# A change to a kernel

A Trainium2 kernel in Tile. Each change is traced through the code before it is run; then its result is given, and at the end why.

## The inputs

From the reference program:

~~~python
D_MODEL = 1024
BATCH = 1
SEQ = 512
DEPTH = 2
ATT_HEADS = 8
ATT_KV_GROUPS = 2
ATT_HPG = ATT_HEADS // ATT_KV_GROUPS
HEAD_DIM = 64
D_ATT = ATT_HEADS * HEAD_DIM
D_KV = ATT_KV_GROUPS * HEAD_DIM
N_BRANCH = 3
CMP_LEN = 32
CMP_STRIDE = 16
CMP_HIDDEN = 256
SLC_BLOCK = 64
SLC_TOPN = 16
WINDOW = 512
Q_BLOCK = 128
SEL_FORCE = 1.0e4
REL_BUCKETS = 32
REL_MAX_DIST = 128
GMLP_GROUPS = 4
GMLP_GROUP_DIM = 64
D_GMLP = GMLP_GROUPS * GMLP_GROUP_DIM
GMLP_CHUNK = 128
SSM_HEADS = 4
SSM_HEAD_DIM = 64
D_SSM = SSM_HEADS * SSM_HEAD_DIM
SSM_GROUPS = 2
SSM_STATE = 128
SSM_CONV = 4
SSM_CHUNK = 256
D_XBC = D_SSM + 2 * SSM_GROUPS * SSM_STATE
D_MIX = D_ATT + D_GMLP + D_SSM
D_ATT_IN = D_ATT + 6 * D_KV + ATT_HEADS * N_BRANCH
D_GMLP_IN = 2 * D_GMLP
D_SSM_IN = D_SSM + D_XBC + SSM_HEADS
D_IN = D_ATT_IN + D_GMLP_IN + D_SSM_IN
D_FF = 2816
N_SUB = 3
ALPHA = (2 * DEPTH) ** 0.25
BETA = (8 * DEPTH) ** -0.25
LN_EPS = 1e-5
_first_inputs = first_inputs
D_MIX_2 = D_MODEL
def setup_inputs(seed=0):
    out = dict(first_inputs(seed))
    for name, value in second_inputs(seed + 1).items():
        if name != "x":
            out[name + "_2"] = value
    return out
def setup_inputs(seed=0):
    import zlib
    import numpy as np
    out = dict(_drawn_inputs(seed))
    spreads = {}
    factors = {'dn_norm_g_2': 5.558, 'sc_norm_g_2': 3.063, 'norm2_g_2': 2.956, 'final_norm_g_2': 2.863}
    for name, (base, spread) in spreads.items():
        noise = np.random.default_rng([zlib.crc32(name.encode()), seed]).standard_normal(out[name].shape)
        drawn = base * np.exp(spread * noise) if base else spread * noise
        out[name] = __import__('jax').numpy.asarray(drawn.astype(out[name].dtype))
    for name, factor in factors.items():
        out[name] = (out[name] * factor).astype(out[name].dtype)
    return out
~~~

## The kernel

This version passes the check below. Parts that the changes do not touch are left out, as marked.

~~~python
import itertools
from contextlib import ExitStack
import numpy as np
import concourse.bass as bass
import concourse.tile as tile
from concourse import mybir
from concourse.masks import make_identity, make_upper_triangular
F32 = mybir.dt.float32
F32R = mybir.dt.float32r
BF16 = mybir.dt.bfloat16
AF = mybir.ActivationFunctionType
ALU = mybir.AluOpType
# ... lines 13 to 15 left out
D = 1024
KC = D // 128
T = 512
NT = T // 128
DFF = 2816
NF = DFF // 128
DEPTH = 2
# ... lines 23 to 28 left out
def bucket_onehot():
# ... lines 30 to 32 left out
    b = np.where(d < 16, d, np.minimum(large, 31))
# ... lines 34 to 37 left out
class Net:
    def __init__(self, ctx, tc, A):
        self.tc, self.nc, self.A = tc, tc.nc, A
# ... lines 41 to 43 left out
        self.rawp = pool("rawp", 2)
        self.wsp = pool("wsp", 3)
        self.small = pool("small", 4)
        self.pg = pool("pg", 3, space=PSUM)
        self.pa = pool("pa", 5, space=PSUM)
# ... lines 49 to 54 left out
        self.ident = self.const.tile([128, 128], F32, name="ident")
        make_identity(nc, self.ident)
# ... lines 57 to 66 left out
    def gbank(self, name="g"):
        return self.pg.tile([128, 512], F32, tag="g", name=name)
    def abank(self, name="a"):
        return self.pa.tile([128, 512], F32, tag="a", name=name)
    def split(self, hi, lo, src, eng=None):
        self.last_copy = self.nc.scalar.copy(hi, src)
        self.last_rest = (eng or self.nc.vector).tensor_tensor(lo, src, hi.bitcast(F32), op=ALU.subtract)
    def rsqrt(self, out, var, eps, scale=1.0):
# ... lines 75 to 77 left out
        self.nc.gpsimd.tensor_scalar(t[:p, :n], var, scale, eps, op0=ALU.mult, op1=ALU.add)
# ... lines 79 to 84 left out
    def load_columns(self, pool, part):
        nc, A = self.nc, self.A
# ... lines 87 to 96 left out
        for g, names in enumerate(groups):
# ... lines 98 to 109 left out
            nc.tensor.transpose(ps[:, :r], rows[:r, :], self.ident[:r, :r])
# ... lines 111 to 114 left out
    def ada_init(self, pool):
        nc, A = self.nc, self.A
        rows = pool.tile([KC, 128], F32, name="crow")
        nc.scalar.dma_start(rows, A["c"].rearrange("o (k p) -> (o k) p", p=128))
        ps = self.abank("cps")
        nc.tensor.transpose(ps[:, :KC], rows, self.ident[:KC, :KC])
# ... lines 121 to 125 left out
        tag, bufs = self.adabuf
        raw = pool.tile([128, D], F32, tag=tag, name="adaraw", bufs=bufs)
# ... lines 128 to 130 left out
    def ada_all(self, items, pool):
        at = [(*i, kc) for i in items for kc in range(KC)]
        ahead = self.ada_load(*at[0], pool)
        for n, (l, s, kind, kc) in enumerate(at):
            raw, last = ahead, kc == KC - 1
            if n + 1 < len(at) and not (last and kind == 2):
# ... lines 137 to 143 left out
            if last:
# ... lines 145 to 148 left out
    def ada_vector(self, l, s, kind, acc, pool):
        nc, A = self.nc, self.A
# ... lines 151 to 153 left out
        else:
            w = 1.0 if s == 1 else 0.5
            gw = self.rows.tile([128, D], F32, tag="gw", name="gw", bufs=2)
# ... lines 157 to 162 left out
            for h in range(2):
# ... lines 164 to 167 left out
                nc.vector.scalar_tensor_tensor(gw[:, sl], ps, w, brow[:, sl], op0=ALU.mult, op1=ALU.add)
            self.mod[l, s, 2] = gw
    def mod_column(self, l, s, kind, acc):
        nc = self.nc
        ps = self.abank("adaps")
# ... lines 173 to 181 left out
        hi = self.base.tile([128, KC, T], F32R, tag="b", name="hThi")
        lo = self.base.tile([128, KC, T], F32R, tag="b", name="hTlo")
        return hi, lo
    def to_hT(self, hT, src, pair, scale, bias, pool):
        nc = self.nc
        hi, lo = hT
        t0 = pair * 256
        for k2 in range(KC // 2):
            ps = self.abank("tps")
            for j in range(2):
                kc = 2 * k2 + j
                for t in range(2):
                    nc.tensor.transpose(ps[:, j * 256 + t * 128:j * 256 + (t + 1) * 128],
                                        src(pair * 2 + t, kc), self.ident)
            h_hi = hi[:, 2 * k2:2 * k2 + 2, t0:t0 + 256]
            h_lo = lo[:, 2 * k2:2 * k2 + 2, t0:t0 + 256]
            if bias is not None:
                h32 = pool.tile([128, 2, 256], F32, tag="t2", name="h32", bufs=self.nt2)
                for j in range(2):
                    kc = 2 * k2 + j
                    p = ps[:, j * 256:(j + 1) * 256]
                    nc.scalar.activation(h_hi[:, j, :], p, AF.Identity, scale=scale[:, kc:kc + 1], bias=bias[:, kc:kc + 1])
                    nc.vector.tensor_scalar(h32[:, j, :], p, scale[:, kc:kc + 1], bias[:, kc:kc + 1], op0=ALU.mult, op1=ALU.add)
                eng = nc.gpsimd if k2 % 2 else nc.vector
                eng.tensor_tensor(h_lo, h32, h_hi.bitcast(F32), op=ALU.subtract)
            else:
                for j in range(2):
                    kc = 2 * k2 + j
                    p = ps[:, j * 256:(j + 1) * 256]
                    nc.scalar.activation(h_hi[:, j, :], p, AF.Copy, scale=scale[:, kc:kc + 1])
                    nc.vector.scalar_tensor_tensor(h_lo[:, j, :], p, scale[:, kc:kc + 1], h_hi[:, j, :].bitcast(F32),
                                                   op0=ALU.mult, op1=ALU.subtract)
    def raw_cols(self, w, c0, n):
        raw = self.rawp.tile([128, KC, n], F32, tag="raw", name="raw")
        self.nc.sync.dma_start(raw, w[:, c0:c0 + n].rearrange("(k p) n -> p k n", p=128))
        return raw
    def split_w(self, src, place=None, eng=None):
        shp = list(src.shape)
        if place is None:
            hi = self.wsp.tile(shp, F32R, tag="hi", name="whi")
            lo = self.wsp.tile(shp, F32R, tag="lo", name="wlo")
        else:
            hi, lo = place
        self.split(hi, lo, src, eng)
        return hi, lo
    def places(self, pool, tags):
        def place(k):
            tag, bufs = tags[k]
            return pool.tile([128, 512], F32R, tag=tag, name="wx", bufs=bufs)
        return place
    def gemm_T(self, ps, w, hT, m=128, ts=slice(0, T)):
        for kc in range(KC):
            self.mm3(ps[:, ts], w[0][:, kc, :m], w[1][:, kc, :m], hT[0][:, kc, ts], hT[1][:, kc, ts], kc == 0, kc == KC - 1)
    def gemm_T_first(self, jobs, hT):
# ... lines 236 to 244 stand in the diff
            raw = self.rawp.tile([128, 2, D], F32, tag="raw", name="raw2")
            nc.sync.dma_start(raw, w[c2 * 256:(c2 + 1) * 256, :].rearrange("(c p) n -> p c n", p=128))
            for j in range(2):
                c, n = 2 * c2 + j, 2 * n2 + j
                if gw is not None:
                    nc.vector.tensor_tensor(raw[:, j, :], raw[:, j, :], gw(), op=ALU.mult)
                k = 4 * (n - (nch - tail))
                if k >= 0:
                    hh = [self.split_w(raw[:, j, h * 512:(h + 1) * 512], [place(k + 2 * h), place(k + 2 * h + 1)]) for h in range(2)]
                    ww = [h[0] for h in hh], [h[1] for h in hh]
                else:
                    ww = [[a[:, 0:512], a[:, 512:1024]] for a in self.split_w(raw[:, j, :])]
                tag, bufs = gtags[n - nch + 2] if gtags and n >= nch - 2 else ("t2", self.nt2)
                ghi, glo = [pool.tile([128, T], F32R, tag=tag, name="g" + k, bufs=bufs) for k in ("hi", "lo")]
# ... lines 259 to 276 stand in the diff
        quarter = lambda t, k, n: t[:, 4 * k:4 * k + 4, 256 * n:256 * n + 256]
        ta = self.base.tile([128, 4, 4, 256], F32R, tag="b", name="ta")
        t = {"t1": (ta[:, 0], ta[:, 1]), "t2": (ta[:, 2], ta[:, 3])}
        for nm in ("t3", "t4"):
            t[nm] = tuple(pool.tile([128, 4, 256], F32R, tag="T", name=nm, bufs=4) for _ in range(2))
        for z in range(2):
            sl = slice(2 * z, 2 * z + 2)
            def b(k, n, eng):
                o = pool.tile([128, 2, 256], F32, tag="g", name="bq", bufs=NF)
                eng.tensor_tensor(o, *[quarter(x, k, n)[:, sl].bitcast(F32) for x in hT], op=ALU.add)
                return o
# ... lines 288 to 300 left out
        A = {(j, k): raw[:, 4 * k:4 * k + 4, 128 * j:128 * j + 128] for j in range(2) for k in range(2)}
# ... lines 302 to 325 left out
    def seven_products(self, loads, rhs, pool):
# ... lines 327 to 333 left out
        gens, slots = {}, {}
        def prepare(s):
            if 2 * s >= 7 * n:
                return
            hi = self.wsp.tile([128, 2, 4, 128], F32R, tag="hi", name="whi")
            lo = self.wsp.tile([128, 2, 4, 128], F32R, tag="lo", name="wlo")
            for j in range(2):
# ... lines 341 to 343 left out
                if m == 0:
                    load(i + 1)
                    gens[i] = self.seven(raws.pop(i), pool)
                    next(gens[i])
# ... lines 348 to 353 left out
        for k in range(7 * n):
# ... lines 355 to 358 left out
            ps = (self.abank if k % 2 else self.gbank)("s")[:, L]
            w, h = slots.pop(k), rhs[m]
# ... lines 361 to 365 left out
            elif m == 1:
                add(u1[:, L], pu[:, L])
            elif m == 2:
                add(pu[:, R], pu[:, L])
            elif m == 3:
                add(u2[:, R], pu[:, R])
            elif m == 4:
                add(u2[:, L], u2[:, R])
            elif m == 5:
                add(u2[:, R], u2[:, R])
                add(pu[:, R], pu[:, R])
            elif m == 6:
# ... lines 378 to 381 left out
    def ffn(self, hT, w1, w3, w2, pool, tick, finish, late, gw=None, gtags=(("sq", 4),) * 2):
        nc = self.nc
        g32 = []
# ... lines 385 to 389 left out
        jobs = [(self.gbank("p"), half(r, j, nc.gpsimd)) for r, j in ((r1, 0), (r1, 1), (r3, 0))]
# ... lines 391 to 395 left out
        for j in range(2):
# ... lines 397 to 401 left out
            else:
                p = self.gbank("p")
                self.gemm_T(p, w, hT)
            next(steps)
            g = gtile()
            nc.vector.tensor_tensor(g, s, p, op=ALU.mult)
            g32.append(g)
            tick(0)
        next(steps)
        for i, u in enumerate(steps):
# ... lines 412 to 415 left out
            else:
                for k in range(2):
                    g = gtile()
                    nc.gpsimd.tensor_tensor(g, s[k], u[k], op=ALU.mult)
                    g32.append(g)
            tick(0)
        n = itertools.count()
        self.adabuf = ("T", 4)
        def rows_tick():
            tick(1)
            if next(n) in (2, 3, 10, 11, 12, 13, 14):
                next(late, None)
        self.gemm_rows(lambda c: g32[c], NF, w2, rows_tick, pool, finish, self.places(pool, [("g", NF)] * 16), gw=gw, gtags=gtags, geng=nc.gpsimd)
    def ln_rows(self, l, s, tile_of):
        gb = []
        for nm in ("ln_g", "ln_b"):
            for h in range(2):
                r = tile_of()
                self.nc.sync.dma_start(r, self.A[nm][l, s:s + 1, h * 512:(h + 1) * 512].partition_broadcast(128))
                gb.append(r)
# ... lines 436 to 471 left out
    def mod_cols(self, l, s, prev):
        nc = self.nc
        sh, sc = self.mod[l, s, 0], self.mod[l, s, 1]
        if prev is None:
# ... lines 476 to 489 left out
        nc, A = self.nc, self.A
# ... lines 491 to 511 left out
    def gelu2(self, out, x, pool, w):
# ... lines 513 to 517 left out
        nc.scalar.activation(t, t, AF.Tanh, scale=GC0 * GC1)
# ... lines 519 to 536 left out
    def conv(self, ps, taps, bias, pool, name):
# ... lines 538 to 543 left out
        if bias is None:
            nc.scalar.activation(y, ps, AF.Copy, scale=taps[-1])
        else:
            nc.scalar.activation(y, ps, AF.Identity, scale=taps[-1], bias=bias)
# ... lines 548 to 551 left out
    def mixer1_consts(self, l):
        nc, A = self.nc, self.A
# ... lines 554 to 560 left out
        c["ng"] = mp.tile([128, 2], F32, name="m1ng")
        nc.vector.tensor_scalar(c["ng"], self.col("ssm_norm_g", l * 2, 2), 0.5, None, op0=ALU.mult)
# ... lines 563 to 585 left out
        raw = self.rawp.tile([128, KC, 256], F32, tag="raw", name="raw")
# ... lines 587 to 589 left out
    def whalf(self, raw, j, eng=None):
        return self.split_w(raw[:, :, j * 128:(j + 1) * 128], None, eng)
    def ftile(self, raw, j, hT, bank, eng=None):
        ps = bank()
        self.gemm_T(ps, self.whalf(raw, j, eng), hT)
        return ps
    def mixer1(self, l, hT, mp):
        nc, A = self.nc, self.A
        c = self.m1
        W = A["w_in"][l]
        oT = mp.tile([128, 8, T], F32, name="oT")
        rc, rk = self.fpair(W, (512, 640)), self.fpair(W, (768, 1024))
        jobs = [(self.gbank("p"), self.whalf(r, j, nc.gpsimd)) for r, j in ((rc, 0), (rc, 1), (rk, 0))]
        self.gemm_T_first(jobs, hT)
        blks = self.blocks(c, [jobs[0][0], jobs[1][0]], oT)
# ... lines 605 to 607 left out
        self.key_stack(kst, kall, 1, self.ftile(rk, 1, hT, self.gbank))
# ... lines 609 to 617 left out
        next(comp)
        for f in range(2):
            self.queries(qs, f, self.ftile(rq, f, hT, self.gbank), mp)
            next(comp)
# ... lines 622 to 625 left out
        fill = self.fillers1(l, W, hT, c, dts, oT, qs, mp)
        back = iter(())
        n = 0
        for g in range(2):
            for i in range(NT):
                st = {}
                for b in range(2):
                    front = self.att_front(g, i, b, st, qs, M, kst, kcst, mp)
                    alive = [front, back]
                    while alive:
                        alive = [a for a in alive if next(a, alive) is not alive]
# ... lines 637 to 639 left out
                    for _ in range(1 + n % 2):
                        next(fill, None)
                    n += 1
                    back = self.att_back(g, i, b, st, vtok, gate, vbd, oT, mp)
        for _ in back:
            pass
        for _ in fill:
            pass
        return oT
    def fillers1(self, l, W, hT, c, dts, oT, qs, mp):
        raw = self.fpair(W, (256, 384))
        for f in (2, 3):
            self.queries(qs, f, self.ftile(raw, f - 2, hT, self.gbank), mp)
            yield
        gm = self.gmlp(l, W, hT, c, self.gmlp_weights(l, mp), oT, mp)
        for _ in range(3):
            next(gm)
            yield
        for f in range(2):
            xbc = []
            r1 = self.fpair(W, (2072 + f * 128, 2328 + f * 128))
            for k in range(3):
                if k == 2:
                    r1 = self.fpair(W, (2584 + f * 128, 1816 + f * 128))
                ps = self.ftile(r1, k % 2, hT, self.gbank, self.nc.gpsimd)
# ... lines 665 to 668 left out
                xbc.append(o)
                yield
            ps = self.ftile(r1, 1, hT, self.gbank, self.nc.gpsimd)
            t = mp.tile([128, 512], F32, tag="t2", name="zt", bufs=self.nt2)
            nc = self.nc
            nc.scalar.activation(t, ps, AF.Tanh, scale=0.5)
            nc.vector.scalar_tensor_tensor(oT[:, 6 + f, :], t, 1.0, ps, op0=ALU.add, op1=ALU.mult)
            yield
            yield from self.ssm(l, f, c, dts, xbc, oT, mp)
# ... lines 678 to 688 left out
    def queries(self, qs, f, ps, mp):
        nc = self.nc
        for hh in range(2):
            q = mp.tile([128, T], F32R, tag="q", name="q", bufs=5)
            r, o = slice(hh * 64, hh * 64 + 64), slice(64 - hh * 64, 128 - hh * 64)
            nc.scalar.activation(q[r, :], ps[r, :], AF.Copy, scale=-0.125)
            nc.vector.scalar_tensor_tensor(q[o, :], ps[r, :], -0.125, q[r, :].bitcast(F32), op0=ALU.mult, op1=ALU.subtract)
            qs[2 * f + hh] = q
    def values(self, W, hT, mp):
        nc = self.nc
        vtok = mp.tile([128, NT, 284], F32, name="vtok")
        banks = [self.gbank("va") if t < 2 else self.abank("va") for t in range(NT)]
        for k0, n in ((0, 3), (3, 3), (6, 2)):
            raw = self.rawp.tile([128, n, 284], F32, tag="raw", name="rawv")
# ... lines 703 to 705 left out
            for k in range(n):
                for t in range(NT):
                    ts = slice(t * 128, (t + 1) * 128)
                    self.mm3(banks[t][:, :284], hT[0][:, k0 + k, ts], hT[1][:, k0 + k, ts], whi[:, k, :], wlo[:, k, :],
                             k0 + k == 0, k0 + k == KC - 1)
        for t in range(NT):
            nc.vector.tensor_copy(vtok[:, t, :], banks[t][:, :284])
        gate = mp.tile([128, NT, 24], F32, name="gate")
        nc.scalar.activation(gate, vtok[:, :, 256:280], AF.Tanh, scale=0.5)
        nc.vector.tensor_scalar(gate, gate, 0.5, 0.5, op0=ALU.mult, op1=ALU.add)
        return vtok, gate
    def blocks(self, c, banks, oT):
        nc = self.nc
        blks = oT[:, 0:4, :].rearrange("p a b -> p (a b)").rearrange("p (j l g n) -> p j l g n", j=2, l=16, g=2)
        nc.gpsimd.memset(blks[:, :, :, :, 31:32], 0.0)
        for j in range(2):
            for g in range(2):
                for r in range(2):
                    src = banks[j][g * 64:g * 64 + 64, :]
# ... lines 725 to 729 left out
    def compress(self, l, c, blks, kcst, vbd, mp):
        nc, A = self.nc, self.A
        for j in range(2):
            hps = self.abank("hid")
            for half in range(2):
                w1 = self.rawp.tile([128, 8, 256], F32, tag="raw", name="cw1")
# ... lines 736 to 746 left out
            for m in range(2):
                nc.tensor.transpose(ps[:, m * 64:(m + 1) * 64], hid[:, m * 128:(m + 1) * 128], self.ident[:64, :64])
            if j == 0:
# ... lines 750 to 754 left out
                nc.scalar.activation(kcst[0], p, AF.Copy, scale=0.5)
# ... lines 756 to 768 left out
    def att_front(self, g, i, b, st, qs, M, kst, kcst, mp):
        nc = self.nc
        w, ts = 128 * (i + 1), slice(i * 128, (i + 1) * 128)
# ... lines 772 to 778 left out
        for q in range(4):
            h = 4 * g + q
            ps = self.abank("s")
            nc.tensor.matmul(ps[:, :w], qs[h][:, ts], hh[:, :w], start=True, stop=False)
            nc.tensor.matmul(ps[:, :w], qs[h][:, ts], ll[:, :w], start=False, stop=True)
# ... lines 784 to 786 left out
            nc.scalar.activation(p[:, :w], p[:, :w], AF.Exp, scale=-1.0, bias=nmin[:, 1 + b, q:q + 1],
                                 accum_out=den[:, 1 + b, q:q + 1])
            st[b].append(p)
            yield
        if b == 0:
            ps = self.abank("cs")
            for q in range(4):
                for k in range(2):
                    nc.tensor.matmul(ps[:, q * 32:(q + 1) * 32], qs[4 * g + q][:, ts], kcst[k][:, g * 32:(g + 1) * 32],
# ... lines 796 to 810 left out
    def att_back(self, g, i, b, st, vtok, gate, vbd, oT, mp):
# ... lines 812 to 828 left out
        def turned(j):
            pt = self.abank("pT")
            for q in range(4):
                nc.tensor.transpose(pt[:, q * 128:(q + 1) * 128], st[b][q][:, j * 128:(j + 1) * 128], self.ident)
# ... lines 833 to 835 left out
        if b == 0:
            pt = self.abank("pcT")
            nc.tensor.transpose(pt[:, :128], st["pc"].rearrange("p a b -> p (a b)"), self.ident)
# ... lines 839 to 853 left out
        if b == 1:
            nc.scalar.copy(oT[:, 2 * g:2 * g + 2, i * 128:(i + 1) * 128], og[:, :256].rearrange("p (a t) -> p a t", a=2))
    def gmlp_weights(self, l, mp):
# ... lines 857 to 859 left out
        ps = self.abank("wsps")
        for g in range(4):
            nc.tensor.transpose(ps[:, g * 128:(g + 1) * 128], ws[:, g, :], self.ident)
# ... lines 863 to 866 left out
    def gmlp(self, l, W, hT, c, wsT, oT, mp):
        nc, A = self.nc, self.A
# ... lines 869 to 872 left out
        banks = [self.gbank("gv") for t in range(2)]
        for k4 in range(2):
            raw = self.rawp.tile([128, 4, 256], F32, tag="raw", name="rawg")
            nc.sync.dma_start(raw, W[k4 * 512:(k4 + 1) * 512, 1560:1816].rearrange("(k p) n -> p k n", p=128))
            whi, wlo = self.split_w(raw)
            for k in range(4):
                kc = k4 * 4 + k
                for t in range(NT):
                    ts = slice(t * 128, (t + 1) * 128)
                    o = banks[t // 2][:, (t % 2) * 256:(t % 2) * 256 + 256]
                    mm = nc.tensor.matmul
                    mm(o, hT[0][:, kc, ts], whi[:, k, :], start=kc == 0 and t % 2 == 0, stop=False)
                    mm(o, hT[0][:, kc, ts], wlo[:, k, :], start=False, stop=False)
                    mm(o, hT[1][:, kc, ts], whi[:, k, :], start=False, stop=kc == KC - 1 and t % 2 == 1)
            yield
        for t2 in range(2):
            self.gelu2(v2[t2].rearrange("p a b -> p (a b)"), banks[t2], mp, 512)
# ... lines 890 to 903 left out
        raw = self.fpair(W, (1304, 1432))
        for f in range(2):
            ps = self.ftile(raw, f, hT, self.gbank, self.nc.gpsimd)
            self.gelu2(oT[:, 4 + f, :], ps, mp, 512)
            yield
        for f in range(2):
# ... lines 910 to 917 left out
            nc.vector.scalar_tensor_tensor(oT[:, 4 + f, :], s.rearrange("p a b -> p (a b)"), 0.5, oT[:, 4 + f, :], op0=ALU.mult, op1=ALU.mult)
# ... lines 919 to 923 left out
    def ssm_steps(self, c, vtok, mp):
# ... lines 925 to 933 left out
        ps = self.abank("aT")
        for t in range(NT):
            nc.tensor.transpose(ps[:4, t * 128:(t + 1) * 128], a[:, t, :], self.ident)
        aT = mp.tile([4, T], F32, tag="t2", name="aT", bufs=self.nt2)
        nc.vector.tensor_copy(aT, ps[:4, :])
        cs = mp.tile([4, 768], F32, name="cs")
        one = self.ones[:4, 0:1].to_broadcast([4, T])
        nc.vector.tensor_tensor_scan(cs[:, 0:512], one, aT, 0.0, op0=ALU.mult, op1=ALU.add)
        nc.vector.tensor_tensor_scan(cs[:, 512:768], one[:, :256], aT[:, 256:512], 0.0, op0=ALU.mult, op1=ALU.add)
        off = [0, 128, 512, 640]
        ps = self.abank("csT")
        for j in range(NT):
            nc.tensor.transpose(ps[:, j * 4:j * 4 + 4], cs[:, off[j]:off[j] + 128], self.ident[:4, :4])
        cc = mp.tile([128, NT, 4], F32, name="cc")
        nc.vector.tensor_scalar(cc, ps[:, :16].rearrange("p (a b) -> p a b", a=NT), -1.0, None, op0=ALU.mult)
        return dt, cs, cc
    def ssm(self, l, f, c, dts, xbc, oT, mp):
        nc = self.nc
        dt, cs, ncc = dts
        xs, B, C = xbc
        ps = self.abank("xT")
        for t in range(NT):
            nc.tensor.transpose(ps[:, t * 128:(t + 1) * 128], xs[:, t * 128:(t + 1) * 128], self.ident)
# ... lines 957 to 959 left out
        sc = []
        for j in range(NT):
# ... lines 962 to 968 left out
            sc.append(s)
        yield
        yps = self.abank("yT")
        for hh in range(2):
            h = 2 * f + hh
            sel = mp.tile([4, 128], F32, tag="sel", name="sel", bufs=2)
            nc.gpsimd.tensor_copy(sel, self.ident[:4, h:h + 1].to_broadcast([4, 128]))
            rb = [self.gbank("rb"), self.gbank("rb")]
            nc.tensor.matmul(rb[0], sel, cs[:, 0:512], start=True, stop=True)
            nc.tensor.matmul(rb[1][:, 0:256], sel, cs[:, 512:768], start=True, stop=True)
# ... lines 979 to 991 left out
        nc.gpsimd.tensor_tensor(g, g, oT[:, 6 + f, :], op=ALU.mult)
        r = self.row_bank(self.rms_cols(self.squares(g, mp), 0.25 / 128, LN_EPS), mp)
        nc.vector.scalar_tensor_tensor(oT[:, 6 + f, :], g, c["ng"][:, f:f + 1], r, op0=ALU.mult, op1=ALU.mult)
# ... lines 995 to 1001 left out
        ps = self.abank("ss")
# ... lines 1003 to 1007 left out
    def rms_cols(self, sq, scale, eps):
        r = self.small.tile([128, NT], F32, tag="rT", name="rT")
        self.rsqrt(r, self.sums_cols(sq), eps, scale)
        return r
    def row_bank(self, r, pool):
        nc = self.nc
        dg = pool.tile([128, NT, 128], F32, tag="t2", name="dg", bufs=self.nt2)
        nc.vector.tensor_tensor(dg, self.ident[:, None, :].to_broadcast([128, NT, 128]), r[:, :, None].to_broadcast([128, NT, 128]), op=ALU.mult)
        ps = self.abank("rowb")
# ... lines 1017 to 1023 left out
    def mixer2(self, l, hT, mp):
        nc, A = self.nc, self.A
        W = A["w_in_2"][l]
        oT = self.base.tile([128, 8, T], F32, tag="b", name="oT")
# ... lines 1028 to 1030 left out
        c["ng"] = mp.tile([128, 1], F32, name="ngc")
        nc.vector.tensor_scalar(c["ng"], self.col("dn_norm_g_2", l), 0.5, None, op0=ALU.mult)
# ... lines 1033 to 1041 left out
        first = [(self.gbank("p"), self.whalf(*next(fs), nc.gpsimd)) for _ in range(3)]
# ... lines 1043 to 1045 left out
        bank = lambda: ahead.pop(0) if ahead else self.ftile(*next(fs), hT, self.gbank)
        self.later = []
        fill = self.fillers2(l, W, hT, c, oT, mp)
        inv = iter(())
        for h in range(4):
            st = {}
            for k, _ in enumerate(self.delta_prep(h, st, c, oT, bank, mp)):
                next(inv, None)
                if h == 0 and k % 2 == 0:
                    next(fill)
            for _ in inv:
                pass
            inv = self.delta_solve(h, st, c, mp)
        for k, _ in enumerate(inv):
# ... lines 1060 to 1071 stand in the diff
        for f in range(4):
            cols += [2568 + f * 128, 3080 + f * 128, 2056 + f * 128]
        fs = self.stream(W, cols[:6])
        for f in range(2):
            yield from self.short_conv(l, f, fs, hT, oT, mp)
        yield from self.delta_gates(W, hT, c, mp)
        fs = self.stream(W, cols[6:])
        for f in range(2, 4):
            yield from self.short_conv(l, f, fs, hT, oT, mp)
    def delta_gates(self, W, hT, c, mp):
        nc = self.nc
        banks = [self.gbank("z") if t < 3 else self.abank("z") for t in range(NT)]
        for k4 in range(2):
            raw = self.rawp.tile([128, 4, 512], F32, tag="raw", name="rawz")
            nc.sync.dma_start(raw, W[k4 * 512:(k4 + 1) * 512, 1536:2048].rearrange("(k p) n -> p k n", p=128))
            for k2 in range(2):
                whi, wlo = self.split_w(raw[:, 2 * k2:2 * k2 + 2, :])
                for k in range(2):
                    kc = 4 * k4 + 2 * k2 + k
                    for t in range(NT):
                        ts = slice(t * 128, (t + 1) * 128)
                        self.mm3(banks[t], hT[0][:, kc, ts], hT[1][:, kc, ts], whi[:, k, :], wlo[:, k, :], kc == 0, kc == KC - 1)
# ... lines 1094 to 1096 left out
        for t in range(NT):
            th = mp.tile([128, T], F32, tag="t2", name="zt", bufs=self.nt2)
            nc.scalar.activation(th, banks[t], AF.Tanh, scale=0.5)
            z = mp.tile([128, T], F32, tag=("e", "kT")[t % 2], name="z", bufs=2)
            nc.vector.scalar_tensor_tensor(z, th, 1.0, banks[t], op0=ALU.add, op1=ALU.mult)
            c["z"].append(z)
        yield
    def decays(self, W, hT, c, mp):
        nc = self.nc
        raw = self.small.tile([128, KC, 8], F32, tag="rawba", name="rawba", bufs=1)
# ... lines 1107 to 1109 left out
        ps = self.abank("ba")
# ... lines 1111 to 1115 left out
        ps = self.abank("baps")
        for i in range(NT):
            nc.tensor.transpose(ps[:, i * 16:i * 16 + 16], baT[:, i * 128:(i + 1) * 128], self.ident[:16, :16])
# ... lines 1119 to 1127 left out
        nc.scalar.activation(beta, ba[:, :, 0:4], AF.Tanh, scale=0.5)
# ... lines 1129 to 1132 left out
        ps = self.abank("gcs")
# ... lines 1134 to 1137 left out
        for i in range(NT):
            nc.tensor.transpose(pr[:4, i * 128:(i + 1) * 128], G[:, i, :], self.ident)
# ... lines 1140 to 1142 left out
        nc.vector.tensor_copy(c["sel"], self.ident[:4, 0:4, None].to_broadcast([4, 4, 128]))
        nc.vector.tensor_tensor(flat(ed), flat(G), ps[:, 16:32], op=ALU.add)
        nc.scalar.activation(c["eG"], G, AF.Exp)
        nc.scalar.activation(ed, ed, AF.Exp, scale=-1.0)
        nc.scalar.activation(flat(c["egl"]), ps[:, 16:32], AF.Exp, scale=-1.0)
    def delta_prep(self, h, st, c, oT, bank, mp):
# ... lines 1149 to 1152 left out
        v4 = lambda ps: ps.rearrange("p (i c) -> p i c", i=NT)
        col = lambda nm: self.small.tile([128, NT], F32, tag=nm, name=nm, bufs=2)
        taps = lambda f: [c["cw"][:, t * 12 + f:t * 12 + f + 1] for t in range(4)]
        cs = [slice(i * 128, (i + 1) * 128) for i in range(NT)]
# ... lines 1157 to 1165 left out
        for i in range(NT):
            nc.scalar.activation(e[:, i, :], rg[:, cs[i]], AF.Relu, scale=-1.0, bias=G[:, i, h:h + 1])
        nc.scalar.activation(e, e, AF.Exp, scale=-1.0)
        eg = t2("eg")
        nc.scalar.activation(eg, rg, AF.Exp)
        ps = self.abank("ktok")
        for i in range(NT):
            nc.tensor.transpose(ps[:, cs[i]], kT[:, cs[i]], self.ident)
        yield
        ss, junk = col("kss"), t2("junk")
        for i in range(NT):
            nc.scalar.activation(junk[:, cs[i]], ps[:, cs[i]], AF.Square, accum_out=ss[:, i:i + 1])
# ... lines 1178 to 1183 left out
        nc.vector.tensor_tensor(kbg, v4(ps), bc4(cb), op=ALU.mult)
        nc.vector.tensor_tensor(c["kdec"][:, :, h, :], v4(ps), bc4(cd), op=ALU.mult)
# ... lines 1186 to 1189 left out
        qT = oT[:, h, :]
# ... lines 1191 to 1193 left out
        for i in range(NT):
            nc.tensor.matmul(kk[:, cs[i]], kT[:, cs[i]], kT[:, cs[i]], start=True, stop=True)
        at = t2("at", [128, NT, 128])
        nc.vector.tensor_tensor(at, v4(kk), e, op=ALU.mult)
        yield
        ps = self.abank("atT")
        for i in range(NT):
            nc.tensor.transpose(ps[:, cs[i]], at[:, i, :], self.ident)
        Al = st["Al"] = mp.tile([128, 2, NT, 64], F32, tag="Al", name="Al", bufs=2)
        for r, z, k in ((0, 0, 0), (1, 0, 1), (1, 1, 0)):
            r = slice(64 * r, 64 * r + 64)
            nc.vector.tensor_tensor(Al[r, z], v4(ps)[r, :, 64 * k:64 * k + 64], brk[r, :, None].to_broadcast([64, NT, 64]), op=ALU.mult)
        qk = self.abank("qk")
        for i in range(NT):
            nc.tensor.matmul(qk[:, cs[i]], kT[:, cs[i]], qT[:, cs[i]], start=True, stop=True)
        nc.vector.tensor_tensor(c["PT"][:, :, h, :], v4(qk), e, op=ALU.mult)
# ... lines 1210 to 1217 left out
        ps = self.abank("vtok")
        for i in range(NT):
            nc.tensor.transpose(ps[:, cs[i]], vT[:, cs[i]], self.ident)
        bv = st["bv"] = own("bv")
        nc.vector.tensor_tensor(bv, v4(ps), bc4(beta[:, :, h]), op=ALU.mult)
        yield
    def delta_solve(self, h, st, c, mp):
        nc = self.nc
        v4 = lambda ps: ps.rearrange("p (i c) -> p i c", i=NT)
        h4 = lambda ps: ps[:, :NT * 64].rearrange("p (i c) -> p i c", i=NT)
        own = lambda nm: mp.tile([128, NT, 64], F32, tag=nm, name=nm, bufs=2)
        cs = [slice(i * 128, (i + 1) * 128) for i in range(NT)]
        top, low = slice(0, 64), slice(64, 128)
        Al = st["Al"]
# ... lines 1232 to 1240 left out
        def turned(bank, x):
            for i in range(NT):
                nc.tensor.transpose(bank[top, cs[i]], x[:, i, :], self.ident)
            return bank[top].rearrange("p (i h c) -> p h i c", i=NT, h=2)
        mm = nc.tensor.matmul
        for lev in range(6):
            Ao = own("Ao")
            nc.gpsimd.tensor_tensor(Ao, Al[:, 0], self.lev[:, lev, None, :].to_broadcast([128, NT, 64]), op=ALU.mult)
# ... lines 1249 to 1268 left out
            else:
                for r, f in diag:
                    nc.vector.tensor_tensor(f, BT[r], t[r], op=ALU.subtract)
                for i in range(NT):
                    nc.tensor.transpose(q[top, i * 64:i * 64 + 64], full[top, i, 0:64], self.ident[top, top])
# ... lines 1274 to 1276 left out
        for i in range(NT):
            mm(p2[top, i * 64:i * 64 + 64], Al[low, 1, i, :], full[low, i, 64:128], start=True, stop=True)
# ... lines 1279 to 1285 left out
        yield
        BT = full
        ps = self.abank("wT")
        for i in range(1, NT):
            nc.tensor.matmul(ps[:, cs[i]], st["kbg"][:, i, :], BT[:, i, :], start=True, stop=True)
        nc.scalar.copy(c["wT"][:, 1:, h, :], v4(ps)[:, 1:])
        ps = self.abank("u0")
        for i in range(NT):
            nc.tensor.matmul(ps[:, cs[i]], BT[:, i, :], st["bv"][:, i, :], start=True, stop=True)
        nc.scalar.copy(c["u0"][:, :, h, :], v4(ps))
        yield
    def delta_scan(self, c, oT, mp):
# ... lines 1298 to 1304 stand in the diff
                vps = self.abank("vn")
                for h in range(4):
                    nc.tensor.matmul(hb(vps, h), c["wT"][:, i, h, :], S[:, h, :], start=True, stop=True)
                vn = mp.tile([128, 4, 128], F32, tag="vn", name="vn", bufs=1)
                nc.vector.tensor_tensor(vn, v4(vps), c["u0"][:, i], op=ALU.add)
            else:
                vn = c["u0"][:, 0]
            if i < NT - 1:
                sps = self.abank("S")
                for h in range(4):
                    nc.tensor.matmul(hb(sps, h), c["kdec"][:, i, h, :], vn[:, h, :], start=True, stop=True)
                Sn = mp.tile([128, 4, 128], F32, tag="S", name="S", bufs=2)
                if i:
                    nc.gpsimd.tensor_tensor(Sn, S, c["egl"][:, i, :, None].to_broadcast([128, 4, 128]), op=ALU.mult)
                    nc.vector.tensor_tensor(Sn, Sn, v4(sps), op=ALU.add)
                else:
                    nc.vector.tensor_copy(Sn, v4(sps))
            ops = self.abank("o")
            if i:
                for h in range(4):
                    nc.tensor.matmul(hb(ops, h), oT[:, h, cs], S[:, h, :], start=h == 0, stop=False)
            for h in range(4):
                nc.tensor.matmul(hb(ops, h), c["PT"][:, i, h, :], vn[:, h, :], start=not i and h == 0, stop=h == 3)
# ... lines 1328 to 1339 stand in the diff
        junk = mp.tile([128, 4, 128], F32, tag="t2", name="junk", bufs=self.nt2)
        for h in range(4):
            nc.scalar.activation(junk[:, h, :], o[:, h, :], AF.Square, accum_out=ss[:, h:h + 1])
        nc.vector.tensor_scalar(fq, c["rq"][:, i, :], 128.0 ** -0.5, None, op0=ALU.mult)
        nc.vector.tensor_tensor(ss, ss, fq, op=ALU.mult)
        nc.vector.tensor_tensor(ss, ss, fq, op=ALU.mult)
        self.rsqrt(rr, ss, EPS, 1.0 / 128)
        nc.vector.tensor_tensor(rr, rr, fq, op=ALU.mult)
        z = c["z"][i].rearrange("p (h d) -> p h d", h=4)
        nc.vector.tensor_tensor(z, z, rr[:, :, None].to_broadcast([128, 4, 128]), op=ALU.mult)
        nc.vector.tensor_tensor(z, z, o, op=ALU.mult)
        return z
    def short_conv(self, l, f, fs, hT, oT, mp):
        nc = self.nc
        t2 = lambda nm, shape=[128, 512]: mp.tile(shape, F32, tag="sc", name=nm, bufs=4)
        def product():
            ps = self.ftile(*next(fs), hT, self.gbank)
            if self.later:
                self.later.pop(0)()
# ... lines 1359 to 1367 left out
        nc.scalar.activation(y, xp[:, 0:T], AF.Copy, scale=tap[0])
# ... lines 1369 to 1376 left out
        def rows():
            nc.vector.scalar_tensor_tensor(oT[:, 4 + f, :], y, self.col("sc_norm_g_2", l * 4 + f), self.row_bank(st["r"], mp), op0=ALU.mult, op1=ALU.mult)
        self.later += [cols, rows]
        yield
    def load_levels(self, lev, pool):
# ... lines 1382 to 1384 left out
        self.nc.vector.tensor_tensor(self.id2, self.ident[:, 0:64], self.ident[:, 64:128], op=ALU.add)
    def spill(self, t):
        self.nc.sync.dma_start(self.xdram[t * 128:(t + 1) * 128, :], self.x[:, t, :])
    def reload(self, src=None):
        self.alloc_x()
        src = self.xdram if src is None else src
# ... lines 1391 to 1408 left out
        nc, A = self.nc, self.A
# ... lines 1410 to 1414 left out
        raw = [pool.tile([128, D], F32, name=f"aw{k}") for k in range(2 * KC)]
# ... lines 1416 to 1435 left out
    def finisher(self, src, cols, pool, post):
        st = {}
        def finish(t, bank):
# ... lines 1439 to 1447 left out
        return finish
    def gains(self, ls, pool, src=None):
        self.reload(src)
        if ls is None:
# ... lines 1452 to 1459 left out
    def block1(self, onehot):
        nc, A = self.nc, self.A
# ... lines 1462 to 1465 left out
        for l in range(DEPTH):
            for s in (0, 2):
                with self.phase(f"ffn{l}{s}", 6) as pool:
# ... lines 1469 to 1483 left out
                    steps.append(self.ada_all(items, pool))
# ... lines 1485 to 1489 left out
                    def tick(rows):
                        due[0] += 2 if rows else max(before, 12) / 22
                        while due[0] >= 1:
                            next(it, None)
                            due[0] -= 1
                    last = l + 1 == DEPTH and s == 2
                    new = {}
                    def post(t, bank):
                        if not last:
# ... lines 1499 to 1506 left out
                    if last:
                        fin = self.finisher(lambda t, kc: half(new[t], kc), lambda: (self.col("norm1_g_2", 0, KC), None), pool, post)
                    else:
                        fin = self.finisher(xrow, lambda: self.mod_cols(*((l, 1) if s == 0 else (l + 1, 0)), (l, s)), pool, post)
                    def finish(t, bank):
                        for _ in it:
                            pass
                        fin(t, bank)
                    self.ffn(self.hT, A["ffn_w1"][l, s // 2], A["ffn_w3"][l, s // 2], A["ffn_w2"][l, s // 2], pool,
                             tick, finish, late, gw=lambda: self.mod[l, s, 2],
                             gtags=[("T" if last else "sq", 4)] * 2)
                if s == 0:
                    with self.phase(f"mix{l}", 6) as pool:
                        oT = self.mixer1(l, self.hT, pool)
# ... lines 1521 to 1529 left out
                        fin = self.finisher(xrow, lambda: self.mod_cols(l, 2, (l, 1)), pool, post)
                        where = [("p", 8)] * 8 + [("pT", 2)] * 2 + [("xbc", 3)] * 3 + [("gv", 2)] * 2 + [("sc0", 1)]
                        self.gemm_rows(lambda k: oT[:, k, :], 8, A["w_out"][l], lambda: None, pool, fin, self.places(pool, where), order=[3, 0, 2, 1],
                                       gw=lambda: self.mod[l, 1, 2], gtags=[("q", 5), ("q", 5)])
# ... lines 1534 to 1536 left out
    def network(self, out, onehot, lev):
        nc, A = self.nc, self.A
        half = self.half
        with ExitStack() as ctx:
            self.rows = ctx.enter_context(self.tc.tile_pool(name="rows", bufs=2))
            self.mc = ctx.enter_context(self.tc.tile_pool(name="mc", bufs=1))
            self.block1(onehot)
        for l in range(DEPTH):
            with self.phase(f"mixb{l}", 8) as pool:
                self.load_levels(lev, pool)
                oT = self.mixer2(l, self.hT, pool)
                self.reload()
                new = {}
                def post(t, bank):
                    self.add_rows(t, bank)
                    self.spill(t)
                    new[t] = self.row_rms(t, self.row_tiles(pool, ("kbg", "bv")))
# ... lines 1554 to 1560 stand in the diff
                    fg = pool.tile([128, D], F32, name="fg")
                    nc.sync.dma_start(fg, A["final_norm_g_2"][None, :].partition_broadcast(128))
                new = {}
                def post(t, bank):
                    self.add_rows(t, bank)
                    if last:
                        r = self.small.tile([128, 1], F32, tag="rr1", name="rr1")
                        xt = self.x[:, t, :]
                        self.rms_stat(xt, self.junk(pool, "pu"), r)
                        for h in range(2):
                            sl = slice(h * 512, (h + 1) * 512)
                            nc.vector.scalar_tensor_tensor(xt[:, sl], xt[:, sl], r, fg[:, sl], op0=ALU.mult, op1=ALU.mult)
# ... lines 1573 to 1576 left out
                fin = post
                if not last:
                    fin = self.finisher(lambda t, kc: half(new[t], kc), lambda: (self.col("norm1_g_2", (l + 1) * KC, KC), None), pool, post)
                self.ffn(self.hT, A["ffn_w_gate_2"][l], A["ffn_w_up_2"][l], A["ffn_w_down_2"][l], pool, lambda rows: None, fin, self.gains(None, pool))
_INS = ['x', 'c', 'rel_bias', 'ada_w', 'ada_b', 'ln_g', 'ln_b', 'ffn_w1', 'ffn_w3', 'ffn_w2', 'w_in', 'w_out', 'cmp_pe',
        'cmp_w1', 'cmp_b1', 'cmp_w2', 'gmlp_ln_g', 'gmlp_ln_b', 'gmlp_ws', 'gmlp_bs', 'ssm_conv_w', 'ssm_conv_b',
        'ssm_dt_bias', 'ssm_a_log', 'ssm_d', 'ssm_norm_g', 'norm1_g_2', 'w_in_2', 'dn_conv_w_2', 'dn_a_log_2',
        'dn_dt_bias_2', 'dn_norm_g_2', 'sc_conv_w_2', 'sc_norm_g_2', 'w_out_2', 'norm2_g_2', 'ffn_w_gate_2',
# ... lines 1585 to 1589 left out
    arrays, A = {}, {}
# ... lines 1591 to 1595 left out
        A[name] = give(name, inputs[name])
# ... lines 1597 to 1603 left out
~~~

## The check

Each version is built for the chip and then run in the instruction-level simulator with its race detector on. The run must end, and the outputs must be finite and agree with the reference within bounds. A version can fail by a data race, a semaphore race, a deadlock, NaN or inf, wrong values, a read of memory that it has not written, or a refusal by the build. The simulator fills memory that was never written with NaN and refuses most reads of bytes that still belong to an earlier tile. Tile gives a tile its slot at its first write; tiles of one tag take their slots in the order in which the code first writes them, while other ready work may be reordered; a deadlock over slots is found when the kernel is built.

## Change 1, to the kernel above

~~~diff
--- before.py
+++ after.py
@@ -236,9 +236,12 @@
         for p in range(2):
             for ps, w in jobs:
                 self.gemm_T(ps, w, hT, ts=slice(p * 256, p * 256 + 256))
-    def gemm_rows(self, g32, nch, w, tick, pool, finish, place, order=None, gw=None, gtags=(), tail=4, geng=None):
-        nc = self.nc
-        banks = [[self.gbank("acc0") if t < 3 else self.abank("acc0"), self.abank("acc1")] for t in range(NT)]
+    def gemm_rows(self, g32, nch, w, tick, pool, finish, place, order=None, gw=None, gtags=(), tail=4, geng=None, between=None):
+        nc = self.nc
+        banks = [[self.gbank("acc0") if t < 3 else self.abank("acc0")] for t in range(NT)]
+        others = lambda: [b.append(self.abank("acc1")) for b in banks]
+        if between is None:
+            others()
         held = []
         order = order or list(range(nch // 2))
         for n2, c2 in enumerate(order):
@@ -259,18 +262,26 @@
                 with self.tc.issue_after(self.last_copy.ins):
                     self.split(ghi, glo, g32(c), geng)
                 held.append((n, ghi, glo, *ww))
-                if n < nch - tail:
+                if between is not None and n < 2:
+                    self._rows_mm(banks, held[n], range(NT), nch, (0,))
+                    if n == 1:
+                        between()
+                        others()
+                        for h in held:
+                            self._rows_mm(banks, h, range(NT), nch, (1,))
+                        held = []
+                elif n < nch - tail:
                     self._rows_mm(banks, held.pop(), range(NT), nch)
                 tick()
         for t in range(NT):
             for h in held:
                 self._rows_mm(banks, h, (t,), nch)
             finish(t, banks[t])
-    def _rows_mm(self, banks, held, ts, nch):
+    def _rows_mm(self, banks, held, ts, nch, hs=(0, 1)):
         c, ghi, glo, whi, wlo = held
         for t in ts:
             a, b = ghi[:, t * 128:(t + 1) * 128], glo[:, t * 128:(t + 1) * 128]
-            for h in range(2):
+            for h in hs:
                 self.mm3(banks[t][h], a, b, whi[h], wlo[h], c == 0, c == nch - 1)
     def half_sums(self, hT, pool):
         nc = self.nc
@@ -1060,12 +1071,9 @@
             if k % 2 == 0:
                 next(fill)
         for _ in self.delta_scan(c, oT, mp):
-            if next(fill, self) is self and self.later:
-                self.later.pop(0)()
+            next(fill, None)
         for _ in fill:
             pass
-        for k in self.later:
-            k()
         return oT
     def fillers2(self, l, W, hT, c, oT, mp):
         cols = []
@@ -1298,7 +1306,7 @@
         nc = self.nc
         hb = lambda t, h: t[:, h * 128:(h + 1) * 128]
         v4 = lambda ps: ps.rearrange("p (h c) -> p h c", h=4)
-        S = None
+        S = last = None
         for i in range(NT):
             cs = slice(i * 128, (i + 1) * 128)
             if i:
@@ -1328,12 +1336,15 @@
             o2 = self.delta_norm(i, v4(ops), c, mp)
             if i < NT - 1:
                 S = Sn
+            if last is not None:
+                last()
+            def last(o2=o2, cs=cs):
+                ps = self.abank("oT")
+                for h in range(4):
+                    nc.tensor.transpose(hb(ps, h), o2[:, h, :], self.ident)
+                nc.scalar.activation(oT[:, 0:4, cs], v4(ps), AF.Copy, scale=c["ng"])
             yield
-            ps = self.abank("oT")
-            for h in range(4):
-                nc.tensor.transpose(hb(ps, h), o2[:, h, :], self.ident)
-            nc.scalar.activation(oT[:, 0:4, cs], v4(ps), AF.Copy, scale=c["ng"])
-            yield
+        self.later.insert(0, last)
     def delta_norm(self, i, o, c, mp):
         nc = self.nc
         ss, fq, rr = [self.small.tile([128, 4], F32, tag=nm, name=nm, bufs=2) for nm in ("ss2", "fq", "rr")]
@@ -1554,7 +1565,7 @@
                 fin = self.finisher(lambda t, kc: half(new[t], kc), lambda: (self.col("norm2_g_2", l * KC, KC), None), pool, post)
                 where = [(t, 2) for t in ("B", "BT", "P", "Ao", "S", "kT") for _ in range(2)] + [("sc", 4)] * 4
                 self.gemm_rows(lambda k: oT[:, k, :], 8, A["w_out_2"][l], lambda: None, pool, fin, self.places(pool, where), order=[2, 0, 1, 3],
-                               gtags=[("e", 2), ("Al", 2)])
+                               gtags=[("e", 2), ("Al", 2)], between=lambda: [k() for k in self.later])
             with self.phase(f"ffnb{l}", 11) as pool:
                 last = l + 1 == DEPTH
                 if last:
~~~

### Trace

1. Hunks in order.
- `gemm_rows` gains `between`. The `acc0` banks are requested first, and the `acc1` banks come from `others()`, either at once or at n == 1.
- The inner loop gives n = 0, 1 a half-0 pass, then `between()`, `others()`, a half-1 pass and `held = []`. It touches PSUM tags `g`/`a` and tags `hi`, `lo`, `t2`.
- `_rows_mm` gains `hs`.
- `mixer2` no longer pops or drains `self.later` at its end.
- `delta_scan` has one yield per trip instead of two. The transposes and the copy into `oT` become `last`, called one trip late, and the final one goes into `self.later`.
- The `mixb` call passes `between=lambda: [k() for k in self.later]`.

2. Callers without `between` first. `others()` runs immediately and appends `acc1` to each of the four lists, so `banks[t][0]` and `banks[t][1]` exist as before. Only the request order changed. Tag `a` gets `acc0[3]` plus four `acc1`, five tiles in `pool("pa", 5, ...)`; tag `g` gets three of three. A slot is taken at the first write, and those writes still run t = 0..3, h = 0, 1. The first branch is skipped because `between is not None` is false.

3. `mixb` call by hand: nch 8, tail 4, order [2, 0, 1, 3].
- n = 0: c = 4, k = 4*(0-4) = -16, so the weights use `split_w` without a place, and `ww` holds two halves of each. `held[0]` goes through `_rows_mm(..., (0,))` into `banks[t][0]` with start flag true.
- n = 1: c = 5, `held[1]` exists, and half 0 accumulates. After `between()` and `others()`, half 1 runs for n = 0 with start true, then n = 1 with start false. Then `held = []`.
- n = 2: c = 0, the `elif` appends and pops one entry, both halves, start false.
- n = 4..7: k = 0, 4, 8, 12; entries are held and the tail loop ends with `c == nch - 1`, stop true.

Each half sees n = 0..7 once and starts once. The halves lie in separate 2 KiB banks, so the clearing of written-bits over a bank (the Trainium skill, PSUM page) does not cross from one half to the other.

4. Do n = 0, 1 read rows of `oT` that `between` has yet to write? They read `oT[:, 4, :]` and `oT[:, 5, :]`, whose writers are the `rows` closures of f = 0 and f = 1. Each `short_conv` takes three filters (`cols += [2568 + ..., 3080 + ..., 2056 + ...]`), and each `product()` pops one pending closure. f = 1 pops cols0, rows0; f = 2 pops cols1, rows1; f = 3 pops cols2, rows2. This takes three products per conv, as the three columns per f suggest. Only cols3 and rows3 remain, and rows3 writes `oT[:, 7, :]`, read at n = 7.

5. The insertion at index 0 could disturb that count. Suppose the scan ends before f = 2 runs its products: the list is [last, cols1, rows1], and three products empty it. Suppose the end falls after one product: [last, rows1], two products left, empty again. After two products: [last], one product left. The same counts hold for f = 3. So rows1 is always emitted before `mixer2` returns, and `for _ in fill: pass` exhausts the convs. The order cols before rows is kept, so `st["r"]` exists when rows reads it.

6. `last` for i = 3 writes `oT[:, 0:4, 384:512]`. The readers are c = 0..3, at n = 2..5, all emitted after `between()`. For i = 0..2, `last()` runs inside trips 1..3. Within trip i, `ops` reads `oT[:, h, cs]` (the queries) before the write to that same `cs`, and later trips read other columns. So no query is overwritten before its use. The default arguments `o2=o2, cs=cs` bind per trip, and the old `last` is called before the `def` rebinds the name.

7. Does `o2` survive? It is `c["z"][i]`: z0, z2 in tag `e`, z1, z3 in tag `kT`, two slots each. z3 is read in the final `last`. The next `kT` tiles come from `where` entries 10 and 11, at n = 6, and `e` from `gtags` at n = 6, both later than the reader in code order. The conv's `y` in tag `sc` is read by rows3, and `sc` places are k = 12..15, at n = 7. Nothing needs those slots earlier.

8. Is there a PSUM slot cycle at `between`? Tag `g` is full with `acc0[0..2]`. Printed closures use `abank`: "oT" in `last`, "ss" beside the column sums, "rowb" in `row_bank`. Tag `a` has `acc0[3]` held and four slots free. Each bank there is released by its reader, and the four `acc1` tiles are first written after them. No closure reads an `acc1`, so the waits run one way. The body of `cols` in `short_conv` is left out; a `gbank` there would block, but nothing printed shows one.

9. SBUF slots at the same moment: tags `hi` and `lo` hold two of three in `wsp`, and no printed closure line asks for those tags. Tag `t2` holds ghi, glo for two n, four tiles; the phase is opened with 8, apparently `nt2`. `row_bank` takes `dg`, and the squares may take some more. Four remain for short-lived tiles. The old tail also held four `t2` tiles at n = 4, 5, so the peak form is known, with the closures' tiles on top. For n = 2, two more are needed, and the half-1 passes have no need of them.

10. Fewer yields in the scan: `next(fill, None)` now runs four times instead of up to eight, and the remainder is drained afterwards. Does any scan trip depend on fill? `delta_norm(0)` reads `c["z"][0]` before the first scan yield, on an unchanged schedule, and `delta_gates` makes all four z in one step. So no z is late.

11. `self.reload()` now precedes the deferred closures. It writes x; `last` and rows3 touch `oT`, z, `y`, `c["ng"]` and small tiles, which stay in the open phase pool or in held tiles. `oT` is held until n = 7 anyway. The list is not cleared, but `self.later = []` in the next `mixer2` precedes any `short_conv` use, so no stale closure runs.

12. Operand rules: `last` is the old transpose and ScalarE copy moved, with PSUM input and SBUF output, legal as listed on the PSUM page. `issue_after(self.last_copy.ins)` follows its own `split_w` directly, so a closure cannot slip between them.

13. Weighing: every deferred write has its reader after it in the code, starts and banks balance, and slot waits show no cycle. The riskiest access is the early read of `oT[:, 5, :]` at n = 1, closed by `self.later.pop(0)()` in f = 2's products. Residual doubt sits in the unprinted `cols` and its `t2` or bank use. The forecast is a pass.

Verdict before the run: it passes the check (chance of passing: 86 in 100).

### Result

The version passed the check.

## Why change 1 passed

A near version deadlocked:

~~~text
DeadlockException: Deadlock detected!
Tile ss_25367 (needed by I-25368, InstMatmult from kernel.py::1004) is waiting for a slot of tag 'a' of pool 'pa' (bufs=5); all of that tag's slots are held by acc0_25330, acc1_25325, acc1_25327, acc1_25329, acc1_25331.
Tile raw_25760 (needed by I-25761, InstDMACopy from kernel.py::216) is waiting for a slot of tag 'raw' (without tag= or offset=, a tile's tag is its name) of pool 'rawp' (bufs=2); all of that tag's slots are held by raw2_25506, raw_25758.
[cut]
~~~

From that version to this one:

~~~diff
--- before.py
+++ after.py
@@ -237,7 +237,10 @@
             for ps, w in jobs:
                 self.gemm_T(ps, w, hT, ts=slice(p * 256, p * 256 + 256))
-    def gemm_rows(self, g32, nch, w, tick, pool, finish, place, order=None, gw=None, gtags=(), tail=4, geng=None):
-        nc = self.nc
-        banks = [[self.gbank("acc0") if t < 3 else self.abank("acc0"), self.abank("acc1")] for t in range(NT)]
+    def gemm_rows(self, g32, nch, w, tick, pool, finish, place, order=None, gw=None, gtags=(), tail=4, geng=None, between=None):
+        nc = self.nc
+        banks = [[self.gbank("acc0") if t < 3 else self.abank("acc0")] for t in range(NT)]
+        others = lambda: [b.append(self.abank("acc1")) for b in banks]
+        if between is None:
+            others()
         held = []
         order = order or list(range(nch // 2))
@@ -260,5 +263,13 @@
                     self.split(ghi, glo, g32(c), geng)
                 held.append((n, ghi, glo, *ww))
-                if n < nch - tail:
+                if between is not None and n < 2:
+                    self._rows_mm(banks, held[n], range(NT), nch, (0,))
+                    if n == 1:
+                        between()
+                        others()
+                        for h in held:
+                            self._rows_mm(banks, h, range(NT), nch, (1,))
+                        held = []
+                elif n < nch - tail:
                     self._rows_mm(banks, held.pop(), range(NT), nch)
                 tick()
@@ -267,9 +278,9 @@
                 self._rows_mm(banks, h, (t,), nch)
             finish(t, banks[t])
-    def _rows_mm(self, banks, held, ts, nch):
+    def _rows_mm(self, banks, held, ts, nch, hs=(0, 1)):
         c, ghi, glo, whi, wlo = held
         for t in ts:
             a, b = ghi[:, t * 128:(t + 1) * 128], glo[:, t * 128:(t + 1) * 128]
-            for h in range(2):
+            for h in hs:
                 self.mm3(banks[t][h], a, b, whi[h], wlo[h], c == 0, c == nch - 1)
     def half_sums(self, hT, pool):
@@ -1554,6 +1565,6 @@
                 fin = self.finisher(lambda t, kc: half(new[t], kc), lambda: (self.col("norm2_g_2", l * KC, KC), None), pool, post)
                 where = [(t, 2) for t in ("B", "BT", "P", "Ao", "S", "kT") for _ in range(2)] + [("sc", 4)] * 4
-                self.gemm_rows(lambda k: oT[:, k, :], 8, A["w_out_2"][l], lambda: self.later and self.later.pop(0)(), pool, fin, self.places(pool, where), order=[2, 0, 1, 3],
-                               gtags=[("e", 2), ("Al", 2)])
+                self.gemm_rows(lambda k: oT[:, k, :], 8, A["w_out_2"][l], lambda: None, pool, fin, self.places(pool, where), order=[2, 0, 1, 3],
+                               gtags=[("e", 2), ("Al", 2)], between=lambda: [k() for k in self.later])
             with self.phase(f"ffnb{l}", 11) as pool:
                 last = l + 1 == DEPTH
~~~

The easiest place to break is tag `a` of pool `pa`, five slots. In `mixb`, `acc0` of t = 3 and four `acc1` fill it, and these accumulators stay held until `finish`. The deferred closures also take `abank` tiles ("oT", "ss", "rowb").

In the near version the closures ran from the tick, `lambda: self.later and self.later.pop(0)()`, which comes after `_rows_mm(banks, held.pop(), range(NT), nch)` has written both halves of all banks. The message shows the result: `ss_25367` waits for a slot of tag `a`, whose five holders are one `acc0` and four `acc1`. Those accumulators need the last rows of `oT`, which the waiting closure must help produce, so no slot is freed.

In this version, n = 0 and n = 1 write half 0 only, `self._rows_mm(banks, held[n], range(NT), nch, (0,))`. Tag `a` then holds one tile, leaving four slots. `between()` issues every closure before `others()` and before any `acc1` write. The rule that decides it is given with the check: a tile takes its slot at its first write, in code order within a tag. The `oT` chunks read early, 4 and 5, are finished before `mixer2` returns.

On a chip. No chip run of this version is shown, and a pass in the simulator leaves that open.

The trace in hindsight. The forecast was right. Step 8 decided it: one `a` slot held, closures first, `acc1` after. Step 4 supplies the other half, that chunks 4 and 5 need no pending closure. Its three products per conv rest on left-out lines of `short_conv`, as the step half admits; the `cols` body in step 8 and the `t2` room in step 9 ("apparently `nt2`") rest on left-out lines too. The pass settles the doubts about `gbank` or `t2` in `cols` for the build and simulator.

To carry over. When work that takes PSUM slots and that the accumulators need is deferred into a loop of long-held accumulators of the same tag, count the tag's slots at the deferred call and check that it is written before the accumulators fill them.
